# A change to a kernel

A Trainium2 kernel in raw Bass. Each change is traced through the code before it is run; then its result is given, and at the end why.

## The inputs

From the reference program:

~~~python
D_MODEL = 1024
BATCH = 1
SEQ = 256
DEPTH = 2
GRID_W = 64
CTX_LEN = 256
N_EVEN = (DEPTH + 1) // 2
N_ODD = DEPTH // 2
D_FF = 4 * D_MODEL
N_MOD = 6
EPS = 1e-6
F32 = jnp.float32
MLA_HEADS = 8
MLA_NOPE = 64
MLA_ROPE = 32
MLA_V = 64
MLA_QK = MLA_NOPE + MLA_ROPE
MLA_Q_RANK = 3 * D_MODEL // 8
MLA_KV_RANK = D_MODEL // 4
ROPE_THETA = 10000.0
Q_BLOCK = 128
GLA_HEADS = 4
GLA_DK = 64
GLA_DV = 128
GLA_GATE_RANK = 16
GLA_GATE_NORM = 16.0
GLA_CHUNK = 64
GDN_HEADS = 8
GDN_DK = 64
GDN_DV = 128
GDN_CONV = 3
GDN_CHUNK = 64
EVEN_SPLITS = (MLA_Q_RANK, MLA_KV_RANK, MLA_ROPE,
               GLA_HEADS * GLA_DK, GLA_HEADS * GLA_DK, GLA_HEADS * GLA_DV, GLA_HEADS * GLA_DV,
               2 * GLA_GATE_RANK)
EVEN_IN = 2240
MIX_WIDTH = MLA_HEADS * MLA_V + GLA_HEADS * GLA_DV
GDN_QKV = 2 * GDN_HEADS * GDN_DK + GDN_HEADS * GDN_DV
ODD_SPLITS = (GDN_QKV, GDN_HEADS * GDN_DV, 2 * GDN_HEADS, 2 * GDN_HEADS)
ODD_IN = 3104
GDN_WIDTH = GDN_HEADS * GDN_DV
ATT_HEADS = 8
def setup_inputs(seed=0):
    out = dict(first_inputs(seed))
    for name, value in second_inputs(seed + 1).items():
        if name != "x":
            out[name + "_2"] = value
    return out
def setup_inputs(seed=0):
    import zlib
    import numpy as np
    out = dict(_drawn_inputs(seed))
    spreads = {}
    factors = {'mla_q_norm': 8.0,
     'mla_kv_norm': 5.23,
     'gla_gate_bias': 3.865,
     'gla_o_norm': 3.458,
     'gdn_o_norm': 2.942,
     'conv_b_2': 25.657,
     'b_igate_2': 64.0,
     'attn_out_norm_2': 8.026,
     'mlstm_out_norm_2': 14.235}
    for name, (base, spread) in spreads.items():
        noise = np.random.default_rng([zlib.crc32(name.encode()), seed]).standard_normal(out[name].shape)
        drawn = base * np.exp(spread * noise) if base else spread * noise
        out[name] = jnp.asarray(drawn.astype(out[name].dtype))
    for name, factor in factors.items():
        out[name] = (out[name] * factor).astype(out[name].dtype)
    return out
~~~

## The kernel

This version passes the check below. Parts that the changes do not touch are left out, as marked.

~~~python
import math
from contextlib import ExitStack
import numpy as np
import concourse.bass as bass
from concourse import mybir
F32 = mybir.dt.float32
F32R = mybir.dt.float32r
I32 = mybir.dt.int32
U32 = mybir.dt.uint32
ALU = mybir.AluOpType
ACT = mybir.ActivationFunctionType
AX = mybir.AxisListType
ds = bass.ds
P = 128
D = 1024
KD = D // P
TL = 256
TC = 256
TA = TL + TC
EPS = 1e-6
PANEL = 2048
PC = PANEL // KD
# ... lines 23 to 32 left out
FFN = 2816
D_FF = 4096
# ... lines 35 to 40 left out
def small_layout():
    common = [
# ... lines 43 to 47 left out
        ("ffn_pre", 2 * KD), ("ffn_post", 2 * KD),
        ("a_log", 16), ("dt_bias", 16), ("b_ig", 8), ("b_fg", 8),
    ]
    early = [
        ("gla_f", P), ("gla_b", P), ("kpe_swap", P), ("chunk_start", TA),
        ("mla_q", TL), ("mla_qc", 1), ("kr_cos", TL), ("kr_sin", TL), ("gate_up", 4 * P), ("gate_bias", 4),
    ]
    late = [("rot", P), ("lev_f", LEVELS * 64), ("lev_b", LEVELS * 64), ("eye64", 64), ("causal", 2 * TL), ("invf", 1)]
# ... lines 56 to 63 left out
def panel_plan():
# ... lines 65 to 67 left out
    mlp = [PANEL] * (2 * D_FF // PC)
    ffn = [PANEL] * (3 * FFN // PC)
    return [first + mlp, delta + mlp, hybrid + ffn, hybrid + ffn]
PLANS = panel_plan()
PLAN = sum(PLANS, [])
def shape_constants():
# ... lines 74 to 84 left out
    c["chunk_start"] = np.broadcast_to((np.arange(TA) % CH != 0)[None, :], (P, TA))
# ... lines 86 to 122 left out
    c["causal"] = np.concatenate([np.where(s <= j + t * P, 0.0, NEG) for t in range(2)], axis=1)
# ... lines 124 to 128 left out
def layout_small(x):
# ... lines 130 to 136 left out
    gate = np.zeros((64, 2, 256), np.float32)
    gate[32:48, 0] = x["gla_gate_up"][0, 0]
    gate[48:64, 1] = x["gla_gate_up"][0, 1]
    put("gate_up", gate.reshape(64, 512))
    put("gate_bias", columns(x["gla_gate_bias"][0]))
    for name, key in (("ada_b", "ada_b"), ("b_mod", "b_mod_2"), ("norm1", "norm1_w"), ("norm2", "norm2_w"),
# ... lines 143 to 147 left out
                      ("ffn_post", "ffn_norm_post_2")):
# ... lines 149 to 163 left out
def down_panels(w):
    n = w.shape[0] // PC
    return list(w.reshape(n, 2, P, D).transpose(0, 2, 1, 3).reshape(n, P, PANEL))
def layout_panels(x):
# ... lines 168 to 171 left out
    feat = np.concatenate([cq, ckv, np.zeros((D, 32), np.float32), glow, kpe, kpe, gq, gk, gg], axis=1)
# ... lines 173 to 182 left out
    def mlp(w1, w2):
# ... lines 184 to 188 left out
    out += mlp(x["mlp_w1"][0], x["mlp_w2"][0])
    w = x["gdn_w_in"][0]
    ab = w[:, 3072:].reshape(D, 4, GDN_HEADS)[:, :, GDN_ORDER].reshape(KD, P, 32)
    out += tall(w[:, 2048:3072]) + [padded(ab.transpose(1, 0, 2).reshape(P, 256))]
    out += tall(w[:, 1024:2048]) + tall(w[:, :1024])
    out += tall(x["gdn_w_out"][0]) + mlp(x["mlp_w1"][1], x["mlp_w2"][1])
    for l in range(2):
# ... lines 196 to 198 left out
        out += tall(np.concatenate([cq, ka, qm, km, om, ki, ki, np.zeros((D, P), np.float32)], axis=1))
        out += tall(va) + tall(vm)
        small = np.concatenate([wi, im, fm, np.zeros((D, 16), np.float32)], axis=1)
# ... lines 202 to 204 left out
        gate = tall(x["w_gate_up_2"][l][:, :FFN])
        up = tall(x["w_gate_up_2"][l][:, FFN:])
        downs = down_panels(x["w_down_2"][l])
        out += [gate[0], up[0]]
        for n in range(len(downs)):
            out += gate[n + 1:n + 2] + up[n + 1:n + 2] + [downs[n]]
    assert len(out) == len(PLAN), (len(out), len(PLAN))
    return np.stack(out)
def layout_rows(x):
    return np.concatenate([w.T.reshape(N_MOD, P, D) for w in (*x["ada_w"], *x["w_mod_2"])])
def layout_conditions(x):
    c = np.stack([x["c"][0], x["c_ctx"].reshape(D), x["c_2"][0]])
    return np.ascontiguousarray(np.broadcast_to(c, (P, 3, D)))
# ... lines 218 to 225 left out
class Program:
    def __init__(self, nc, ctx, panels, rows, conditions, small, xin, pos, out):
# ... lines 228 to 233 left out
        self.wh = self.sb("w_high", [P, 2, PANEL], F32R)
        self.wl = self.sb("w_low", [P, 2, PANEL], F32R)
        assert nc.sbuf_base - self.split_at == 4 * PANEL * 4
        self.cst = self.sb("constants", [P, SMALL_CHIP])
        self.xT = self.sb("x_features", [P, KD, TA])
        self.mod1 = [self.sb(f"mod1_{l}", [P, N_MOD, 2]) for l in range(2)]
        self.mod2 = [self.sb(f"mod2_{l}", [P, N_MOD, 1]) for l in range(2)]
        self.ps = ctx.enter_context(nc.psum_tensor("banks", [P, 8, 512], F32))
# ... lines 242 to 247 left out
        self.slots = self.sb("mod_rows", [P, ROWS, D])
        self.cond = [self.sb(f"silu_condition_{v}", [P, D]) for v in range(2)]
# ... lines 250 to 262 left out
    def c(self, name):
        _, at, width = SMALL[name]
        return self.cst[:, at:at + width]
    def take(self, count, sem, per_panel, first=0):
        ms = list(range(self.m, self.m + count))
        self.m += count
        for j, m in enumerate(ms):
            self.ends[m] = (sem, first + per_panel * (j + 1))
        return ms
    def landed_count(self, m):
        return 16 * (m // RAW + 1)
    def in_loop(self, value, m, q):
        if q is None:
            return value(m)
        return q * (value(m + PER_LOOP) - value(m)) + value(m)
    def split_act(self, act, m, q=None):
# ... lines 279 to 282 left out
            act.wait_ge(sem, self.in_loop(lambda x: self.ends[x][1], m - 2, q))
        self.nc.scalar.activation(self.wh[:, m % 2, 0:width], self.raw[:, slot, 0:width],
                                  ACT.Copy).then_inc(self.w_high, 1)
    def split_dve(self, dve, m, q=None):
        slot, width = m % RAW, PLAN[m]
        dve.wait_ge(self.w_high, self.in_loop(lambda x: x + 1, m, q))
        self.nc.vector.tensor_tensor(self.wl[:, m % 2, 0:width], self.raw[:, slot, 0:width],
                                     self.wh[:, m % 2, 0:width].bitcast(F32),
                                     ALU.subtract).then_inc(self.w_split, 1)
    def split_upto(self, which, eng, m):
        while self.split_next[which] <= m:
            (self.split_act if which == "act" else self.split_dve)(eng, self.split_next[which])
            self.split_next[which] += 1
    def presplit(self, count=2):
        @self.block.scalar
        def _(act):
            self.split_upto("act", act, self.m + count - 1)
        @self.block.vector
        def _(dve):
# ... lines 302 to 314 stand in the diff
        @self.block.sync
        def _(sp):
            n = self.streamed
            while n < RAW:
                sp.dma_start(self.raw[:, n, :], self.panels[n, :, :]).then_inc(self.landed[n], 16)
                n += 1
            turns = (total - n) // RAW
            with sp.Fori(0, turns) as q:
                for s in range(n, n + RAW):
                    sp.wait_ge(self.w_split, q * RAW + (s - RAW + 1))
                    sp.dma_start(self.raw[:, s % RAW, :],
                                 self.panels[ds(q * RAW + s, 1), :, :].rearrange("a p n -> p (a n)")
                                 ).then_inc(self.landed[s % RAW], 16)
            for n in range(n + turns * RAW, total):
                sp.wait_ge(self.w_split, n - RAW + 1)
                sp.dma_start(self.raw[:, n % RAW, :], self.panels[n, :, :]).then_inc(self.landed[n % RAW], 16)
        self.streamed = total
    def silu(self, name, source, cond):
        landed, ready = self.sem(f"{name}_landed"), self.sem(f"{name}_ready")
# ... lines 334 to 342 left out
    def first_modulation(self, name, ready, mod, bias, scope):
        nc, groups = self.nc, FIRST // GROUP
        buf = self.sb(f"{name}_rows", [P, FIRST, D], ctx=scope)
        junk = self.sb(f"{name}_junk", [P, 2, D], ctx=scope)
# ... lines 347 to 369 left out
    def beside_modulation(self, name, layer, first, count, per_panel, ready, mod, bias):
# ... lines 371 to 380 left out
        def step(which, eng, p):
            if which != "dve":
                return
            if p == 0:
                for w in ready:
                    eng.wait_ge(*w)
            for i in range(p * per_panel, min((p + 1) * per_panel, count)):
                eng.wait_ge(landed[i % ROWS], 16 * (i // ROWS + 1))
                for v in range(2):
                    if i or v:
                        eng.wait_ge(done, 2 * i + v)
                    nc.vector.scalar_tensor_tensor(
                        self.slots[:, i % ROWS, :] if v else self.scratch[:], self.slots[:, i % ROWS, :], 1.0,
                        self.cond[v][:], ALU.mult, ALU.mult,
                        accum_out=mod[:, first + i, v:v + 1]).then_inc(done, 1)
                if i == count - 1:
                    eng.wait_ge(done, 2 * count)
                    part = mod[:, first:first + count, :]
                    nc.vector.tensor_tensor(part, part, spread(bias[:, first:first + count], 2, 2),
                                            ALU.add).then_inc(out, 1)
        return step, [(out, 1)]
    def modulation(self, name, layer, first, count, ready, nv, mod, bias):
# ... lines 403 to 405 left out
        halvings = D.bit_length() - 1
        sums = nv * (halvings + 1)
        steps = sums + 2
        @self.block.gpsimd
        def _(pool):
# ... lines 411 to 415 left out
            def block(q, s, target, again):
# ... lines 417 to 423 left out
                for n in range(1, halvings + 1):
                    half = D >> n
# ... lines 426 to 430 left out
                wait(sums)
# ... lines 432 to 452 left out
    def rstd(self, tmp, name, src, src_ready, groups, n, dim, matrix, bank=0, squares=None,
# ... lines 454 to 457 left out
        if squares is None:
            squares = self.sb(f"{name}_squares", [P, nb, n], ctx=tmp)
        r = self.sb(f"{name}_rstd", [P, g, n], ctx=tmp)
        root = self.sb(f"{name}_root", [P, g, n], ctx=tmp)
        sq_ready, summed, root_ready, ready = (
            self.sem(f"{name}_{s}") for s in ("squares_ready", "summed", "root_ready", "rstd_ready"))
        nbanks = (g + per_bank - 1) // per_bank
        sums = self.ps[:, bank:bank + nbanks, :].rearrange("p b n -> p (b n)")[:, 0:g * n]\
            .rearrange("p (g n) -> p g n", n=n)
        @self.block.scalar
        def _(act):
            for b in range(nb):
# ... lines 470 to 475 left out
                nc.scalar.activation(squares[:, b, :], src[:, b, :], ACT.Square).then_inc(sq_ready, 1)
            act.wait_ge(summed, 1)
            first = ACT.Sqrt if g == 1 else ACT.Ln
            nc.scalar.activation(root[:], sums, first, bias=self.c("eps"), scale=1.0 / dim).then_inc(root_ready, 1)
# ... lines 480 to 483 left out
        def _(pe):
            for i, blocks in enumerate(groups):
                for b in blocks:
                    pe.wait_ge(sq_ready, b + 1)
                    last = nc.tensor.matmul(sums[:, i, :], matrix, squares[:, b, :],
# ... lines 489 to 491 left out
        def _(dve):
            if meanwhile is not None:
# ... lines 494 to 497 left out
        return r, squares, [(ready, 1)]
    def split_blocks(self, name, a, a_ready, high, low, counts=None):
        nc = self.nc
        nb = a.shape[1]
        h_ready, ready = self.sem(f"{name}_high_ready"), self.sem(f"{name}_split_ready")
        @self.block.scalar
        def _(act):
            for k in range(nb):
                act.wait_ge(a_ready, k + 1 if counts is None else counts[k])
# ... lines 507 to 514 left out
    def norm_modulate(self, name, weight, mod, nv, shift, scale, n, high, low, ready, bank=0, work=None,
# ... lines 516 to 518 left out
        with ExitStack() as tmp:
            x = self.xT[:, :, 0:n]
            gain = self.sb(f"{name}_gain", [P, KD, nv], ctx=tmp)
            scaled, normed, high_ready, split = (self.sem(f"{name}_{s}") for s in (
                "scaled", "normed", "high_ready", "split_ready"))
            half = n // nv
            part = lambda buf, k, v: buf[:, k, v * half:(v + 1) * half]
            t = (scaled_x if scaled_x is not None else self.sb(f"{name}_scaled_x", [P, KD, n], ctx=tmp))
            def scale_x(dve, _):
                for w in ready(0) if callable(ready) else ready:
                    dve.wait_ge(*w)
                self.dve_chain.then(dve, nc.vector.scalar_tensor_tensor(
                    gain[:], mod[:, scale:scale + KD, 0:nv], 1.0, spread(weight, 2, nv), ALU.add, ALU.mult))
                for k in range(KD):
# ... lines 533 to 535 left out
                    for v in range(nv):
                        last = nc.vector.tensor_scalar(part(t, k, v), part(x, k, v), gain[:, k, v:v + 1],
                                                       None, ALU.mult)
                    last.then_inc(scaled, 1)
            r, _, r_ready = self.rstd(tmp, name, x, ready, [list(range(KD))], n, D, self.c("ones"), bank, work,
                                      meanwhile=scale_x)
            @self.block.vector
            def _(dve):
                for w in r_ready:
                    dve.wait_ge(*w)
                for step in range(KD + 1):
                    k = step
                    if k < KD:
                        dve.wait_ge(scaled, k + 1)
                        nc.vector.tensor_tensor(t[:, k, :], t[:, k, :], r[:, 0, :],
                                                ALU.mult).then_inc(normed, 1)
                    k = step - 1
# ... lines 553 to 560 left out
            def _(act):
                for k in range(KD):
                    act.wait_ge(normed, k + 1)
# ... lines 564 to 568 left out
    def linear(self, name, panels, per_panel, nblocks, product, evac, x_ready, engines=("dve", "act"),
# ... lines 570 to 573 left out
        ms = self.take(panels, done, per_panel)
# ... lines 575 to 591 left out
        def take_out(which, eng):
            for w in after:
                eng.wait_ge(*w)
            for p, m in enumerate(ms):
                self.split_upto(which, eng, min(m + 1, ms[-1]))
                if beside is not None:
# ... lines 598 to 609 left out
    def features(self, high, low, n, nk, offset):
        def product(q, m, bank):
            return self.product3(bank[:, 0:n],
                                 lambda k: self.wh[:, m % 2, offset(q, k):offset(q, k) + P],
                                 lambda k: self.wl[:, m % 2, offset(q, k):offset(q, k) + P],
                                 lambda k: high[:, k, 0:n], lambda k: low[:, k, 0:n], nk)
        return product
    def tokens(self, high, low, tiles, width, nk):
        def product(q, m, bank):
            t = q % tiles
            return self.product3(bank[:, 0:width],
                                 lambda k: high[:, k, t * P:(t + 1) * P], lambda k: low[:, k, t * P:(t + 1) * P],
                                 lambda k: self.wh[:, m % 2, k * width:(k + 1) * width],
                                 lambda k: self.wl[:, m % 2, k * width:(k + 1) * width], nk)
        return product
    def copy_out(self, target):
        def evac(q, which, eng, bank):
            dst = target(q)
            src = bank[:, 0:dst.shape[-1]]
            if which == "act":
                return self.nc.scalar.activation(dst, src, ACT.Copy)
            return self.nc.vector.tensor_copy(dst, src)
        return evac
    def add_gated(self, mod, gate, nv, n):
        half = n // nv
        def evac(q, which, eng, bank):
            for v in range(nv):
                x = self.xT[:, q, v * half:(v + 1) * half]
                last = self.nc.vector.scalar_tensor_tensor(
                    x, bank[:, v * half:(v + 1) * half], mod[:, gate + q, v:v + 1], x, ALU.mult, ALU.add)
            return last
        return evac
    def feed_forward(self, name, chunks, gated, n, high, low, a_ready, y, y_free):
# ... lines 643 to 648 stand in the diff
        first = self.m
        kinds = [("up", 0, u) for u in range(ups)]
        for c in range(chunks):
            if c + 1 < chunks:
                kinds += [("up", c + 1, u) for u in range(ups)]
            kinds += [("down", c, 0)]
        m_of = {}
        for kind, c, u in kinds:
# ... lines 657 to 663 stand in the diff
        hid = self.sb(f"{name}_hidden", [P, 2, n], ctx=tmp)
        hh = self.sb(f"{name}_hidden_h", [P, per, 2, n], F32R, ctx=tmp)
        hl = self.sb(f"{name}_hidden_l", [P, per, 2, n], F32R, ctx=tmp)
        ps = self.ps
        def pe_up(pe, cs, q=None):
            c = cs if q is None else q * per + cs
            for u in range(ups):
                self.wait_split(pe, m_of["up", cs, u], q)
                m = m_of["up", cs, u]
                if u == 0 and cs >= 1:
                    pe.wait_ge(h_ready, c)
                for b in range(2):
                    if cs == 0 and u == 0 and b == 0:
                        self.operand_wait = lambda k: pe.wait_ge(a_ready[0][0], k + 1)
                    last = self.product3(ps[:, 2 * u + b, 0:n],
                                         lambda k: self.wh[:, m % 2, k * PC + b * P:k * PC + (b + 1) * P],
                                         lambda k: self.wl[:, m % 2, k * PC + b * P:k * PC + (b + 1) * P],
# ... lines 681 to 687 stand in the diff
            pe.wait_ge(hid_ready, c + 1)
            for g in range(4):
                if cs > 0 or g >= 2:
                    pe.wait_ge(y_ready, c * 4 + (g - 1))
                for o in (2 * g, 2 * g + 1):
                    last = self.product3(ps[:, 4 + o % 4, 0:n],
                                         lambda k: self.wh[:, m % 2, k * D + o * P:k * D + (o + 1) * P],
                                         lambda k: self.wl[:, m % 2, k * D + o * P:k * D + (o + 1) * P],
                                         lambda k: hh[:, cs % per, k, :], lambda k: hl[:, cs % per, k, :], 2)
                last.then_inc(down_done, 1)
        def act_up(act, cs, q=None):
            c = cs if q is None else q * per + cs
            if cs >= 1:
                act.wait_ge(h_ready, c)
            act.wait_ge(up_done, c * ups + 1)
            nc.scalar.activation(act_buf[:], ps[:, 0:2, 0:n], ACT.Silu if gated else ACT.Relu).then_inc(r_ready, 1)
        def act_high(act, cs, q=None):
# ... lines 705 to 711 stand in the diff
            dve.wait_ge(r_ready, c + 1)
            dve.wait_ge(up_done, (c + 1) * ups)
            if cs >= 1:
                dve.wait_ge(hid_ready, c)
            if gated:
                ins = nc.vector.tensor_tensor(hid[:], act_buf[:], ps[:, 2:4, 0:n], ALU.mult)
            else:
                ins = nc.vector.scalar_tensor_tensor(hid[:], ps[:, 0:2, 0:n], 0.0, act_buf[:], ALU.max, ALU.mult)
            ins.then_inc(h_ready, 1)
        def dve_low(dve, cs, q=None):
            c = cs if q is None else q * per + cs
            dve.wait_ge(hh_ready, c + 1)
            nc.vector.tensor_tensor(hl[:, cs % per], hid[:], hh[:, cs % per].bitcast(F32),
                                    ALU.subtract).then_inc(hid_ready, 1)
        def dve_add(dve, cs, q=None, groups=range(4)):
            c = cs if q is None else q * per + cs
            for g in groups:
                dve.wait_ge(down_done, c * 4 + (g + 1))
                src, dst = ps[:, 4 + 2 * (g % 2):6 + 2 * (g % 2), 0:n], y[:, 2 * g:2 * g + 2, 0:n]
                if cs == 0:
                    ins = nc.vector.tensor_copy(dst, src)
                else:
                    dve.wait_ge(y_ready, c * 4 + (g - 3))
                    ins = nc.vector.tensor_tensor(dst, src, dst, ALU.add)
                ins.then_inc(y_ready, 1)
        def turn(body, eng):
            for j in range(per):
                body(eng, j, None)
            with eng.Fori(0, (chunks - 1) // per - 1) as q:
                for j in range(per):
                    body(eng, per + j, q)
        assert (chunks - 1) % per == 0
        def split(which, m, q):
            def go(eng):
                (self.split_act if which == "act" else self.split_dve)(eng, m, q)
            return go
        def step(which, up, high_or_low, add):
            def body(eng, cs, q):
                for u in range(1, ups):
                    split(which, m_of["up", cs + 1, u], q)(eng)
                split(which, m_of["down", cs, 0], q)(eng)
                up(eng, cs + 1, q)
                if add:
                    add(eng, cs, q, range(0, 1))
                high_or_low(eng, cs + 1, q)
                if add:
                    add(eng, cs, q, range(1, 2))
                split(which, m_of["down", cs, 0] + 1, q)(eng)
# ... lines 760 to 767 stand in the diff
                pe_down(pe, cs, q)
            turn(body, pe)
            pe_down(pe, chunks - 1)
        @self.block.scalar
        def _(act):
            self.split_upto("act", act, first + ups)
            act_up(act, 0)
            act_high(act, 0)
            turn(step("act", act_up, act_high, None), act)
            self.split_next["act"] = last_m + 1
        @self.block.vector
        def _(dve):
            for w in y_free:
                dve.wait_ge(*w)
# ... lines 782 to 792 stand in the diff
        def _(dve):
            for w in y_ready:
                dve.wait_ge(*w)
            for k in range(KD):
                for v in range(nv):
                    x = self.xT[:, k, v * half:(v + 1) * half]
                    last = nc.vector.scalar_tensor_tensor(
                        x, y[:, k, v * half:(v + 1) * half], mod[:, gate + k, v:v + 1], x, ALU.mult, ALU.add)
                last.then_inc(ready, 1)
        return [(ready, KD)]
def tall_offset(q, k):
    return k * PC + (q % 2) * P
def whole_split(pr, scope, name, a, ready, n):
    nc = pr.nc
    pr.presplit()
    high = pr.sb(f"{name}_h", [P, KD, n], F32R, ctx=scope)
    low = pr.sb(f"{name}_l", [P, KD, n], F32R, ctx=scope)
    h_ready, l_ready = pr.sem(f"{name}_high_ready"), pr.sem(f"{name}_split_ready")
    @pr.block.scalar
# ... lines 812 to 827 left out
def even_mixer(pr, high, low, a_ready, mod, tmp_a, beside):
    nc, ps, c = pr.nc, pr.ps, pr.c
    N = TA
# ... lines 831 to 836 left out
    proj = pr.linear("even_in", 7, 2, 14, pr.features(high, low, N, KD, tall_offset),
                     pr.copy_out(target), a_ready, beside=beside, rising=True)
# ... lines 839 to 842 left out
    ready = proj + vals
# ... lines 844 to 1008 left out
def mla(pr, pa, y, ready):
    nc, ps, c = pr.nc, pr.ps, pr.c
    N = TA
# ... lines 1012 to 1016 left out
    with ExitStack() as t:
        parts = {}
        for name, blocks, norm in (("cq", (0, 3), "q_norm"), ("ckv", (3, 5), "kv_norm")):
# ... lines 1020 to 1023 left out
            with ExitStack() as t2:
                r, a, r_ready = pr.rstd(t2, name, src, ready, [list(range(nb))], N, nb * P, c("ones"))
                a_ready = pr.sem(f"{name}_normed")
                @pr.block.vector
                def _(dve):
                    for w in r_ready:
                        dve.wait_ge(*w)
                    for k in range(nb):
                        nc.vector.scalar_tensor_tensor(a[:, k, :], src[:, k, :], c(norm)[:, k:k + 1], r[:, 0, :],
                                                       ALU.mult, ALU.mult).then_inc(a_ready, 1)
                parts[name] = (hi, lo, pr.split_blocks(name, a, a_ready, hi, lo))
# ... lines 1035 to 1043 left out
        def _(dve):
            r = slice(64, P)
            nc.vector.tensor_copy(kr[r, TL:TA], pa[r, 5, TL:TA])
# ... lines 1047 to 1054 left out
        pr.after_mla = (k_full, 1)
        def q_out(q, which, eng, bank):
            nc.vector.tensor_tensor(qT[:, q, 0:TL], bank[:, 0:TL], c("mla_q"), ALU.mult)
            return nc.vector.tensor_scalar(qT[:, q, TL:TA], bank[:, TL:TA], c("mla_qc"), None, ALU.mult)
        def k_out(q, which, eng, bank):
            if which == "act":
                return nc.scalar.activation(kT[0:64, q, :], bank[0:64, :], ACT.Copy)
            return nc.vector.tensor_copy(kT[0:64, q, :], bank[0:64, :])
# ... lines 1063 to 1070 left out
        ready = q_ready + k_ready + v_ready + [(k_full, 1)]
    tasks = [(i, h) for i in range(4) for h in range(MLA_HEADS)]
    with ExitStack() as t:
        att = pr.sb("mla_att", [P, 4, 512], ctx=t)
        def spec(n):
            i, h = tasks[n]
            lo = 0 if i < 2 else TL
            return dict(q=lambda: qT[:, h, i * P:(i + 1) * P], k=lambda: kT[:, h, lo:TA], keys=TA - lo,
# ... lines 1079 to 1096 left out
def attention(pr, scope, name, ntasks, spec, scale, width, ready, mask=None):
    nc, ps, c = pr.nc, pr.ps, pr.c
# ... lines 1099 to 1179 left out
def odd_mixer(pr, mod, scope, norm_w, ready):
    nc, ps, c = pr.nc, pr.ps, pr.c
    N, H = TA, GDN_HEADS
# ... lines 1183 to 1185 left out
    gate = pr.sb("odd_gate", [P, H, TL], ctx=inner)
# ... lines 1187 to 1194 left out
    high = pr.sb("a1_h", [P, KD, N], F32R, ctx=tmp_a)
    low = pr.sb("a1_l", [P, KD, N], F32R, ctx=tmp_a)
    a_ready = pr.norm_modulate("norm1_1", norm_w, mod, 2, 0, 8, N, high, low, ready, work=pre,
                               scaled_x=v_tok.rearrange("p i (k n) -> p (i k) n", n=N))
    g_ready = pr.linear("odd_g", 4, 2, 8, pr.features(high, low, TL, KD, tall_offset),
                        pr.copy_out(lambda q: gate[:, q, :]), a_ready)
    ab_ready = pr.linear("odd_ab_in", 1, 4, 4, pr.tokens(high, low, 4, 32, KD),
                         pr.copy_out(lambda q: ab[:, q, :]), g_ready)
    def conv_out(first):
        def evac(q, which, eng, bank):
            tap = lambda n: c("gdn_conv")[:, n * 16 + first + q:n * 16 + first + q + 1]
            src = bank[:, 0:N].rearrange("p (s t) -> p s t", s=2)
# ... lines 1207 to 1245 left out
    normed = pr.sem("odd_qk_normed")
    k_turned, kt_ready = pr.sem("odd_k_turned"), pr.sem("odd_k_tokens")
    with ExitStack() as t:
        r, _, r_ready = pr.rstd(t, "odd_k", pre[:, 4:8, :], [(qk_act, 1)], [[0], [1], [2], [3]], N, 1, c("block64"))
        @pr.block.vector
        def _(dve):
            for w in r_ready:
                dve.wait_ge(*w)
            nc.vector.tensor_tensor(kT[:], pre[:, 4:8, :], r[:], ALU.mult).then_inc(normed, 1)
    with ExitStack() as t:
        r, _, r_ready = pr.rstd(t, "odd_q", pre[:, 0:4, 0:TL], [(normed, 1)], [[0], [1], [2], [3]], TL, 1,
                                c("block64"), bank=4)
        @pr.block.vector
        def _(dve):
            for w in r_ready:
                dve.wait_ge(*w)
            nc.vector.scalar_tensor_tensor(qT[:], pre[:, 0:4, 0:TL], GDN_DK ** -0.5, r[:], ALU.mult, ALU.mult)\
                .then_inc(normed, 1)
    @pr.block.tensor
    def _(pe):
        pe.wait_ge(normed, 2)
# ... lines 1267 to 1317 left out
    def _(act):
        act.wait_ge(normed, 2)
# ... lines 1320 to 1356 left out
    S = pr.sb("odd_S", [P, 2, 4, P], ctx=t)
# ... lines 1358 to 1376 left out
    both = lambda d: ps[:, 4 + 2 * d:6 + 2 * d, :].rearrange("p b (s n) -> p (b s) n", n=P)
# ... lines 1378 to 1381 left out
    for u in range(STEPS):
        for n in range(TOP):
            for kind in ("t", "xy") if n else ("t",):
                for a in range(2):
                    for what in kind:
# ... lines 1387 to 1762 left out
    pr.after_rule = (u_done, 2 * STEPS)
    t.close()
    gate_ready, done = pr.sem("odd_gate_ready"), pr.sem("odd_gated")
    with ExitStack() as t:
        @pr.block.scalar
        def _(act):
            nc.scalar.activation(gate[:], gate[:], ACT.Silu).then_inc(gate_ready, 1)
        def gated(dve, _):
            dve.wait_ge(gate_ready, 1)
            dve.wait_ge(o_out, lats)
            ch.then(dve, nc.vector.scalar_tensor_tensor(gate[:], gate[:], c("gdn_o"), y[:], ALU.mult, ALU.mult))
# ... lines 1774 to 1776 left out
        def _(dve):
            for w in r_ready:
                dve.wait_ge(*w)
            for h in range(H):
                nc.vector.tensor_tensor(y[:, h, :], gate[:, h, :], r[:, h, :], ALU.mult).then_inc(done, 1)
    inner.close()
    return y, lambda k: [(done, k + 1)]
def rope_tables(pr, pos_in, cos, sin):
    nc, c, ch = pr.nc, pr.c, pr.dve_chain
    turn = 2.0 * math.pi
    c1 = 6.28125
    c2 = float(np.float32(np.round((turn - c1) * 2.0 ** 20) / 2.0 ** 20))
    c3 = turn - c1 - c2
    magic = 1.5 * 2.0 ** 23
    limit = 3.1415925
    angles_ready, ready = pr.sem("angles_ready"), pr.sem("rope_tables_ready")
    with ExitStack() as t:
        ang = pr.sb("rope_angle", [P, TL], ctx=t)
        k = pr.sb("rope_turns", [P, TL], ctx=t)
        @pr.block.vector
        def _(dve):
            dve.wait_ge(pos_in, 16)
            ch.then(dve, nc.vector.tensor_copy(k[:], pr.pos_sb[:]))
            ch.then(dve, nc.vector.tensor_scalar(ang[:], k[:], c("invf"), None, ALU.mult))
            for dst, quarter in ((sin, 0.0), (cos, 0.25)):
                ch.then(dve, nc.vector.tensor_scalar(k[:], ang[:], 1.0 / turn, quarter, ALU.mult, ALU.add))
                ch.then(dve, nc.vector.tensor_scalar(k[:], k[:], magic, None, ALU.add))
                ch.then(dve, nc.vector.tensor_scalar(k[:], k[:], magic, None, ALU.subtract))
                ch.then(dve, nc.vector.scalar_tensor_tensor(dst[:], k[:], -c1, ang[:], ALU.mult, ALU.add))
                ch.then(dve, nc.vector.scalar_tensor_tensor(dst[:], k[:], -c2, dst[:], ALU.mult, ALU.add))
                ch.then(dve, nc.vector.scalar_tensor_tensor(dst[:], k[:], -c3, dst[:], ALU.mult, ALU.add))
                ch.then(dve, nc.vector.tensor_scalar(dst[:], dst[:], quarter * turn, limit, ALU.add, ALU.min))
                last = nc.vector.tensor_scalar(dst[:], dst[:], -limit, None, ALU.max)
                last.then_inc(angles_ready, 1)
        @pr.block.scalar
        def _(act):
            act.wait_ge(angles_ready, 2)
# ... lines 1814 to 1821 stand in the diff
        @pr.block.vector
        def _(dve):
            nc.vector.tensor_tensor(gain[:], mod[:, gate:gate + KD, 0], weight, ALU.mult)
            for w in r_ready:
# ... lines 1826 to 1836 stand in the diff
    nc, ps, c, ch = pr.nc, pr.ps, pr.c, pr.dve_chain
    N = TL
    CQ, KA, QM, OM, KI = 0, 2, 6, 14, 18
    inner = ExitStack()
    pj = pr.sb("mix_proj", [P, 19, N], ctx=inner)
    vt = pr.sb("mix_v", [P, 2, 512], ctx=inner)
    vm = pr.sb("mix_vm", [P, 2, 512], ctx=inner)
    sm = pr.sb("mix_small", [P, 2, 32], ctx=inner)
    qr = pr.sb("mix_q", [P, 8, N], ctx=inner)
    tmp_a = ExitStack()
    high = pr.sb("mix_a_h", [P, KD, N], F32R, ctx=tmp_a)
    low = pr.sb("mix_a_l", [P, KD, N], F32R, ctx=tmp_a)
    a_ready = pr.norm_modulate("mix_pre", pre_w, mod, 1, 0, 8, N, high, low, ready)
    def in_out(q, which, eng, bank):
        dst, src = pj[:, q, :], bank[:, 0:N]
        if which == "act":
            return nc.scalar.activation(dst, src, ACT.Copy)
        b = q - QM
        tap = lambda n: c("conv_w")[:, l * 32 + n * 8 + b:l * 32 + n * 8 + b + 1]
# ... lines 1856 to 1864 left out
    in_ready = pr.linear("mix_in", 10, 2, 19, pr.features(high, low, N, KD, tall_offset), in_out, a_ready,
# ... lines 1866 to 1873 left out
    with ExitStack() as t:
# ... lines 1875 to 1878 left out
        a_ready = pr.sem("mix_cq_normed")
        @pr.block.vector
        def _(dve):
            for w in r_ready:
                dve.wait_ge(*w)
            for k in range(2):
                nc.vector.scalar_tensor_tensor(a[:, k, :], src[:, k, :], c("q_lat")[:, 2 * l + k:2 * l + k + 1],
                                               r[:, 0, :], ALU.mult, ALU.mult).then_inc(a_ready, 1)
        cq_ready = pr.split_blocks("mix_cq", a, a_ready, hi, lo)
# ... lines 1888 to 1924 left out
    causal = c("causal").rearrange("p (i n) -> p i n", i=2)
    i_done, i_relu, i_added, mask_ready = (pr.sem(f"index_{x}") for x in (
        "products", "relu_out", "added", "mask_ready"))
    with ExitStack() as t2:
# ... lines 1929 to 1953 left out
        def _(dve):
            ch.then(dve, nc.vector.tensor_scalar(w_idx[:], sm[:, :, 0:8], (8 * 64) ** -0.5, None, ALU.mult))
            for n, (i, h) in enumerate(tasks):
# ... lines 1957 to 1960 left out
                nc.vector.scalar_tensor_tensor(score[:, i, 0:w], relu[:, n % 2, 0:w], w_idx[:, i, h:h + 1],
                                               score[:, i, 0:w] if h else causal[:, i, 0:w],
                                               ALU.mult, ALU.add).then_inc(i_added, 1)
            dve.wait_ge(i_added, len(tasks))
            for i in range(2):
# ... lines 1966 to 1973 left out
                nc.vector.scalar_tensor_tensor(amask[:, i, 0:w], work[:, i, 0:w], NEG, causal[:, i, 0:w],
# ... lines 1975 to 1985 left out
    with ExitStack() as t2:
# ... lines 1987 to 1991 left out
        S = pr.sb("ml_scores", [P, 2, 4, N], ctx=t2)
# ... lines 1993 to 2000 left out
        def _(dve):
# ... lines 2002 to 2012 left out
            for i in range(2):
                w = (i + 1) * P
                ch.then(dve, nc.vector.tensor_tensor(W[:, i, :, 0:w], row[:, :, 0:w], spread(causal[:, i, 0:w], 1, 4),
# ... lines 2016 to 2112 left out
    with ExitStack() as t:
        r1, _, r1_ready = pr.rstd(t, "att_norm", y[:, 0:4, :], [(y_out, 2)], one, N, ATT_D, c("block64"))
        r2, _, r2_ready = pr.rstd(t, "ml_norm", y[:, 4:8, :], r1_ready, one, N, ML_D, c("ones"), bank=2)
# ... lines 2116 to 2129 left out
def build(nc, panels, rows, conditions, small, xin, pos, out):
    with ExitStack() as ctx:
        pr = Program(nc, ctx, panels, rows, conditions, small, xin, pos, out)
        const_in, late_in, x_in = (pr.sem(f"{n}_landed") for n in ("constants", "later_constants", "x"))
        ends = [sum(len(p) for p in PLANS[:i + 1]) for i in range(len(PLANS))]
        ada_b = [pr.c("ada_b")[:, l * N_MOD:(l + 1) * N_MOD] for l in range(2)]
        b_mod = [pr.c("b_mod")[:, l * N_MOD:(l + 1) * N_MOD] for l in range(2)]
        norm = lambda name, l: pr.c(name)[:, l * KD:(l + 1) * KD]
        def mixer_out(name, y, ready, mod, nv, n, scope, mod_ready=()):
            with ExitStack() as t:
                high, low, y_split = whole_split(pr, t, name, y[:, :, 0:n], ready, n)
                got = pr.linear(name, 4, 2, 8, pr.features(high, low, n, KD, tall_offset),
                                pr.add_gated(mod, 16, nv, n), y_split, engines=("dve",), after=mod_ready, rising=True)
            scope.close()
            return got
        def mlp(l, mod, nv, n, ready, mod_ready=()):
            with ExitStack() as t:
                y = pr.sb(f"mlp{l}_y", [P, KD, n], ctx=t)
                high = pr.sb(f"mlp{l}_a_h", [P, KD, n], F32R, ctx=t)
# ... lines 2149 to 2155 stand in the diff
            @pr.block.sync
            def _(sp):
                for w in ready:
                    sp.wait_ge(*w)
                sp.dma_start(out, src).then_inc(stored, 16)
                sp.wait_ge(stored, 16)
        pair = ExitStack()
        pr.scratch = pr.sb("mod_scratch", [P, D], ctx=pair)
        def layer0():
            mod = pr.mod1[0]
            silu_ready = pr.silu("c", pr.conditions[:, 0:2, :], pr.cond)
            first = ExitStack()
            load, mod_ready = pr.first_modulation("mod1_0a", silu_ready + [(const_in, 16)], mod, ada_b[0], first)
            @pr.block.sync
            def _(sp):
                load(sp, 0)
                sp.dma_start(pr.cst[:, 0:SMALL_FIRST], small[:, 0:SMALL_FIRST]).then_inc(const_in, 16)
                load(sp, 1)
                sp.dma_start(pr.xT[:], xin).then_inc(x_in, 16)
# ... lines 2175 to 2180 left out
            pr.y = pr.sb("even_y", [P, KD, TA], ctx=ab)
            pr.pa = pr.sb("even_pa", [P, 6, TA], ctx=ab)
            pr.pb_scope = ExitStack()
            pr.pb = pr.sb("even_pb", [P, 8, TA], ctx=pr.pb_scope)
            pr.gv = pr.sb("even_gv", [P, 4, 512], ctx=pr.pb_scope)
            tmp_a = ExitStack()
            high = pr.sb("a0_h", [P, KD, TA], F32R, ctx=tmp_a)
            low = pr.sb("a0_l", [P, KD, TA], F32R, ctx=tmp_a)
            a_ready = pr.norm_modulate("norm1_0", norm("norm1", 0), mod, 2, 0, 8, TA, high, low,
                                       mod_ready + [(x_in, 16)], work=pr.y, scaled_x=pr.pb)
            ready = even_mixer(pr, high, low, a_ready, mod, tmp_a, beside)
# ... lines 2192 to 2195 left out
            ready = mixer_out("even_out", pr.y, ready, mod, 2, TA, ab, rest_ready)
            mlp(0, mod, 2, TA, ready, last_ready)
        def layer1():
            @pr.block.sync
            def _(sp):
                sp.dma_start(pr.cst[:, SMALL_SHARED:SMALL_SHARED + SMALL_W - SMALL_FIRST],
# ... lines 2202 to 2209 left out
            y, ready = odd_mixer(pr, mod, scope, norm("norm1", 1), [(late_in, 16)])
            pr.modulation("mod2_0b", 2, 8, FIRST, sooner + [pr.after_rule], 1, pr.mod2[0], b_mod[0])
            ready = mixer_out("odd_out", y, ready, mod, 1, TL, scope)
            ready = mlp(1, mod, 1, TL, ready, last_ready)
            done = pr.sem("final_normed")
            with ExitStack() as t:
                x = pr.xT[:, :, 0:TL]
                r, a, r_ready = pr.rstd(t, "final", x, lambda k: [(ready[0][0], k + 1)], [list(range(KD))], TL, D, pr.c("ones"))
                @pr.block.vector
                def _(dve):
# ... lines 2220 to 2222 left out
                    nc.vector.tensor_tensor(x, x, spread(norm("final", 0), 2, TL), ALU.mult).then_inc(done, 1)
        def second(l):
# ... lines 2225 to 2231 left out
                pos_in = pr.sem("positions_landed")
                @pr.block.scalar
                def _(act):
                    act.dma_start(pr.pos_sb[:], pos).then_inc(pos_in, 16)
                ready += rope_tables(pr, pos_in, pr.cos, pr.sin)
            with ExitStack() as t:
                out_y = pr.sb("mix_out", [P, KD, TL], ctx=t)
                y = pr.sb("mix_y", [P, KD, TL], ctx=t)
                y_ready = hybrid_mixer(pr, l, mod, y, pr.cos, pr.sin, norm("mix_pre", l), ready)
                high, low, y_split = whole_split(pr, t, "mix_y", y[:], y_ready, TL)
                ready = pr.linear("mix_out", 4, 2, 8, pr.features(high, low, TL, KD, tall_offset),
                                  pr.copy_out(lambda q: out_y[:, q, :]), y_split, rising=True)
                (act_out, _), (dve_out, _) = ready
                added = post_add(pr, "mix_post", out_y[:], lambda k: [(act_out if k % 2 else dve_out, k // 2 + 1)],
                                 mod, 16, norm("mix_post", l), 4)
            with ExitStack() as t:
                y = pr.sb("ffn_y", [P, KD, TL], ctx=t)
                high = pr.sb("ffn_a_h", [P, KD, TL], F32R, ctx=t)
# ... lines 2250 to 2258 stand in the diff
        for layer in layers:
            with nc.cleanup_on_exit():
                with nc.Block() as pr.block:
                    pr.layer_m = pr.m
                    layer()
            pair.close()
            if layer is layer1:
                pr.pos_sb = pr.sb("positions", [P, TL], I32)
                pr.cos, pr.sin = pr.sb("rope_cos", [P, TL]), pr.sb("rope_sin", [P, TL])
def kernel(**inputs):
    from concourse import bacc
    from concourse.bass_utils import run_bass_kernel_spmd
    x = {name: np.asarray(value) for name, value in inputs.items()}
    residual = np.concatenate([x["x"][0], x["ctx"][0]]).reshape(TA, KD, P).transpose(2, 1, 0)
    arrays = {
        "panels": layout_panels(x),
        "rows": layout_rows(x),
        "conditions": layout_conditions(x),
# ... lines 2277 to 2281 left out
    args = [nc.dram_tensor(f"{n}_dram", a.shape, mybir.dt.from_np(a.dtype), kind="ExternalInput").ap()
            for n, a in arrays.items()]
    out = nc.dram_tensor("out_dram", (P, KD, TL), F32, kind="ExternalOutput").ap()
    build(nc, *args, out)
    got = run_bass_kernel_spmd(nc, [{f"{n}_dram": a for n, a in arrays.items()}], core_ids=[0])
    return got.results[0]["out_dram"].transpose(2, 1, 0).reshape(1, TL, D)
~~~

## The check

Each version is built for the chip and then run in the instruction-level simulator with its race detector on. The run must end, and the outputs must be finite and agree with the reference within bounds. A version can fail by a data race, a semaphore race, a deadlock, NaN or inf, wrong values, a read of memory that it has not written, or a refusal by the build. The simulator fills memory that was never written with NaN and refuses most reads of bytes that still belong to an earlier tile.

## Change 1, to the kernel above

~~~diff
--- before.py
+++ after.py
@@ -302,13 +302,13 @@
             self.split_upto("dve", dve, self.m + count - 1)
     def wait_split(self, pe, m, q=None):
         pe.wait_ge(self.w_split, self.in_loop(lambda x: x + 1, m, q))
-    def product3(self, out, sh, sl, mh, ml, nk):
+    def product3(self, out, sh, sl, mh, ml, nk, opens=True, closes=True):
         for k in range(nk):
             if self.operand_wait is not None:
                 self.operand_wait(k)
-            self.nc.tensor.matmul(out, sh(k), ml(k), start=(k == 0), stop=False)
+            self.nc.tensor.matmul(out, sh(k), ml(k), start=(opens and k == 0), stop=False)
             self.nc.tensor.matmul(out, sh(k), mh(k), start=False, stop=False)
-            last = self.nc.tensor.matmul(out, sl(k), mh(k), start=False, stop=(k == nk - 1))
+            last = self.nc.tensor.matmul(out, sl(k), mh(k), start=False, stop=(closes and k == nk - 1))
         return last
     def stream(self, end):
         total = min(end + RAW, len(PLAN))
@@ -643,6 +643,9 @@
         nc = self.nc
         ups = 2 if gated else 1
         per = PER_LOOP // (ups + 1)
+        keep = n <= 256
+        signals = 1 if keep else 4
+        sums = self.ps[:, 4:8, :].rearrange("p b (o n) -> p (b o) n", n=n) if keep else None
         up_done, down_done, r_ready, h_ready, hh_ready, hid_ready, y_ready = (
             self.sem(f"{name}_{s}") for s in ("up_products", "down_products", "activated", "hidden_ready",
                                               "hidden_high", "hidden_split", "added"))
@@ -657,7 +660,7 @@
             if kind == "up":
                 m_of[kind, c, u] = self.take(1, up_done, 1, c * ups + u)[0]
             else:
-                m_of[kind, c, u] = self.take(1, down_done, 4, 4 * c)[0]
+                m_of[kind, c, u] = self.take(1, down_done, signals, signals * c)[0]
         last_m = self.m - 1
         tmp = ExitStack()
         act_buf = self.sb(f"{name}_activated", [P, 2, n], ctx=tmp)
@@ -681,7 +684,23 @@
                                          lambda k: high[:, k, 0:n], lambda k: low[:, k, 0:n], KD)
                     self.operand_wait = None
                 last.then_inc(up_done, 1)
-        def pe_down(pe, cs, q=None):
+        def open_sums(pe):
+            zero, any_rows = self.c("causal")[0:1, TL:TL + P], self.cst[0:1, 0:512]
+            for b in range(4, 8):
+                nc.tensor.matmul(ps[:, b, :], zero, any_rows, start=True, stop=False)
+        def pe_down_kept(pe, cs, q=None):
+            c = cs if q is None else q * per + cs
+            m = m_of["down", cs, 0]
+            self.wait_split(pe, m, q)
+            pe.wait_ge(hid_ready, c + 1)
+            for o in range(KD):
+                last = self.product3(sums[:, o, :],
+                                     lambda k: self.wh[:, m % 2, k * D + o * P:k * D + (o + 1) * P],
+                                     lambda k: self.wl[:, m % 2, k * D + o * P:k * D + (o + 1) * P],
+                                     lambda k: hh[:, cs % per, k, :], lambda k: hl[:, cs % per, k, :], 2,
+                                     opens=False, closes=(cs == chunks - 1))
+            last.then_inc(down_done, 1)
+        def pe_down_added(pe, cs, q=None):
             c = cs if q is None else q * per + cs
             m = m_of["down", cs, 0]
             self.wait_split(pe, m, q)
@@ -705,7 +724,7 @@
             c = cs if q is None else q * per + cs
             act.wait_ge(h_ready, c + 1)
             if cs >= per:
-                act.wait_ge(down_done, c * 4 + 4 * (1 - per))
+                act.wait_ge(down_done, c * signals + signals * (1 - per))
             nc.scalar.activation(hh[:, cs % per], hid[:], ACT.Copy).then_inc(hh_ready, 1)
         def dve_up(dve, cs, q=None):
             c = cs if q is None else q * per + cs
@@ -760,8 +779,11 @@
                 if add:
                     add(eng, cs, q, range(2, 4))
             return body
+        pe_down = pe_down_kept if keep else pe_down_added
         @self.block.tensor
         def _(pe):
+            if keep:
+                open_sums(pe)
             pe_up(pe, 0)
             def body(pe, cs, q):
                 pe_up(pe, cs + 1, q)
@@ -782,11 +804,14 @@
             self.split_upto("dve", dve, first + ups)
             dve_up(dve, 0)
             dve_low(dve, 0)
-            turn(step("dve", dve_up, dve_low, dve_add), dve)
-            dve_add(dve, chunks - 1)
+            turn(step("dve", dve_up, dve_low, None if keep else dve_add), dve)
+            if not keep:
+                dve_add(dve, chunks - 1)
             self.split_next["dve"] = last_m + 1
         tmp.close()
-        return [(y_ready, 4 * chunks)]
+        if keep:
+            return sums, [(down_done, chunks)]
+        return y, [(y_ready, 4 * chunks)]
     def add_feed_forward(self, name, y, y_ready, mod, gate, nv, n):
         nc, ready, half = self.nc, self.sem(f"{name}_added_to_x"), n // nv
         @self.block.vector
@@ -1814,8 +1839,9 @@
             nc.scalar.activation(sin[:], sin[:], ACT.Sin).then_inc(ready, 1)
             nc.scalar.activation(cos[:], cos[:], ACT.Sin).then_inc(ready, 1)
     return [(ready, 2)]
-def post_add(pr, name, y, y_ready, mod, gate, weight, bank, squares=None):
+def post_add(pr, name, y, y_ready, mod, gate, weight, bank, squares=None, scaled=None):
     nc, ready, normed = pr.nc, pr.sem(f"{name}_added_to_x"), pr.sem(f"{name}_normed")
+    scaled = y if scaled is None else scaled
     with ExitStack() as t:
         r, _, r_ready = pr.rstd(t, name, y, y_ready, [list(range(KD))], TL, D, pr.c("ones"), bank, squares)
         gain = pr.sb(f"{name}_gain", [P, KD], ctx=t)
@@ -1826,11 +1852,12 @@
                 dve.wait_ge(*w)
             for step in range(KD + 1):
                 if step < KD:
-                    nc.vector.tensor_tensor(y[:, step, :], y[:, step, :], r[:, 0, :], ALU.mult).then_inc(normed, 1)
+                    nc.vector.tensor_tensor(scaled[:, step, :], y[:, step, :], r[:, 0, :],
+                                            ALU.mult).then_inc(normed, 1)
                 if step:
                     k, x = step - 1, pr.xT[:, step - 1, 0:TL]
                     dve.wait_ge(normed, step)
-                    nc.vector.scalar_tensor_tensor(x, y[:, k, :], gain[:, k:k + 1], x, ALU.mult,
+                    nc.vector.scalar_tensor_tensor(x, scaled[:, k, :], gain[:, k:k + 1], x, ALU.mult,
                                                    ALU.add).then_inc(ready, 1)
     return [(ready, KD)]
 def hybrid_mixer(pr, l, mod, y, cos, sin, pre_w, ready):
@@ -2149,7 +2176,7 @@
                 low = pr.sb(f"mlp{l}_a_l", [P, KD, n], F32R, ctx=t)
                 a_ready = pr.norm_modulate(f"norm2_{l}", norm("norm2", l), mod, nv, 24, 32, n, high, low,
                                            lambda k: [(ready[0][0], k + 1)], bank=4, scaled_x=y)
-                y_ready = pr.feed_forward(f"mlp{l}", D_FF // 256, False, n, high, low, a_ready, y, [])
+                y, y_ready = pr.feed_forward(f"mlp{l}", D_FF // 256, False, n, high, low, a_ready, y, [])
                 return pr.add_feed_forward(f"mlp{l}", y, y_ready + list(mod_ready), mod, 40, nv, n)
         def store(ready, src):
             stored = pr.sem("out_stored")
@@ -2250,9 +2277,9 @@
                 low = pr.sb("ffn_a_l", [P, KD, TL], F32R, ctx=t)
                 a_ready = pr.norm_modulate("ffn_pre", norm("ffn_pre", l), mod, 1, 24, 32, TL, high, low,
                                            lambda k: [(added[0][0], k + 1)] + rest_ready, bank=4, scaled_x=y)
-                y_ready = pr.feed_forward("ffn", FFN // 256, True, TL, high, low, a_ready, y, [])
-                ready = post_add(pr, "ffn_post", y[:], lambda k: [(y_ready[0][0], y_ready[0][1] - 3 + k // 2)],
-                                 mod, 40, norm("ffn_post", l), 0, pr.xT[:, :, TL:TA])
+                sums, sums_ready = pr.feed_forward("ffn", FFN // 256, True, TL, high, low, a_ready, y, [])
+                ready = post_add(pr, "ffn_post", sums, sums_ready, mod, 40, norm("ffn_post", l), 0,
+                                 pr.xT[:, :, TL:TA], scaled=y)
             if l == 1:
                 store(ready, pr.xT[:, :, 0:TL])
         layers = [layer0, layer1, lambda: second(0), lambda: second(1)]
~~~

### Trace

1. The hunks, in order.
 - `product3`: gains `opens` and `closes`, which gate `start` and `stop`.
 - `feed_forward` head: `keep = n <= 256`, `signals`, and `sums`, a view of PSUM banks 4..7 as [P, 8, 256].
 - `take` for down panels: `signals` increments per chunk of `down_done`.
 - New `open_sums` (four matmuls, banks 4..7, `start=True`), new `pe_down_kept`, and the old body renamed `pe_down_added`.
 - `act_high`: its `down_done` count is scaled by `signals`.
 - PE block: `open_sums(pe)` goes before `pe_up(pe, 0)`.
 - DVE block: `dve_add` is dropped when kept; the return value becomes a pair.
 - `post_add`: separate `scaled` target.
 - Callers in `mlp` and `second` take the pair.

2. Which calls take the new path? `mlp(0, ...)` has n = TA = 512, so keep is False, signals = 4 and `sums` is None. `pe_down_added` and `dve_add` stay, and `y` comes back. `act_high` waits for c*4 + 4*(1-per), as before. `mlp(1, ...)` has n = TL = 256 and takes the kept path; so do both ffn calls. Layer 0 is unchanged in effect.

3. Shapes of `sums`: each bank holds 512 fp32, giving two groups of 256. `sums[:, o, :]` is bank 4 + o//2, columns (o%2)*256 onward. Each output lies within one bank, and the view merges b (step 512) with o (step 256, count 2) evenly. This closes.

4. Do the flags sum correctly? `first_mm` clears the bits of a whole bank, so a `start` per half-bank would damage its neighbour. Here one 512-wide matmul per bank opens it and sets all columns, and every later product has `opens=False`. Chunks 0..15 accumulate. Chunk 15 is issued by `pe_down(pe, chunks - 1)` with cs = 15 and closes; inside `turn`, cs stays below 15 and never closes. For ffn, chunks = 11 and cs = 10 closes. On the chip this is sound.

5. Is the opening value zero? `causal` columns TL..TL+127 are block t = 1, with values 0 where s <= j + 128. On partition 0, s runs 0..127, so all are 0.0. `cst[0:1, 0:512]` comes from the constants DMA `small[:, 0:SMALL_FIRST]`; the layout of those columns is partly left out, but they are finite constants. Zero times finite gives zero. `causal` is a late constant, landed by `late_in`, which layer 1's first norm waits on. PE consumes that norm's result long before the mlp. Both operands are plain F32 with one partition, in SBUF, and the output is PSUM: legal for TensorE. This closes.

6. Counts on `down_done` when kept: one increment per chunk. Panel ends are c + 1 through `take(1, down_done, 1, c)`. `act_high` for c = per waits per + 1 - per = 1, that is chunk 0's down, which last read `hh[:, 0]`. In the loop, c = q*per + cs gives c + 1 - per. `split_act` takes its release from `ends` by linear step, and the step is now per per turn. `hl` is written by DVE after `hh_ready`, which follows the same wait. These agree.

7. Removing `dve_add` also removes the PE waits on `y_ready`. Those protected banks 4..7 against DVE reads between chunks, and none remain. The consumers wait `(down_done, chunks)`, i.e. 16 or 11, all products done.

8. Now the placement of `open_sums`. Who used banks 4..7 just before? In `mlp`, `norm_modulate(f"norm2_{l}", ..., bank=4, scaled_x=y)` calls `rstd` with bank 4. There g = 1 and n = 256, so its `sums` is bank 4, columns 0..255. PE writes it with `nc.tensor.matmul(sums[:, i, :], matrix, squares[:, b, :],` for b = 0..7, and the last raises `summed`. ACT then runs `act.wait_ge(summed, 1)` and `nc.scalar.activation(root[:], sums, first, bias=...)`, reading bank 4.

9. What does PE wait for after those eight matmuls? The next PE code is the feed-forward tensor block: `if keep: open_sums(pe)`. The function holds no `wait_ge`. Its first instruction is `nc.tensor.matmul(ps[:, 4, :], zero, any_rows, start=True, stop=False)`, on the bank ACT is about to read. The three lines left out after the `rstd` matmul stand between its argument list and the vector block, where the rest of the call, the `summed` increment and a decorator belong. The other `norm_modulate` blocks printed are for DVE and ACT.

10. Could some other wait order it? In the earlier version PE's next work was `pe_up(pe, 0)`, which begins with `wait_split` and then `operand_wait`, a wait on `a_ready` k + 1. That operand is built from `r`, made from `root`, so it implied ACT's read was finished; bank 4 was then first written in `pe_down`. Now `open_sums` precedes both waits. `root_ready` is not waited on by PE in any printed line. The PE queue orders `open_sums` only after the `rstd` matmuls, not after the ACT read that follows them.

11. Run it for layer 1. The eighth `rstd` matmul completes and `summed` = 1. PE's next matmul writes bank 4, all 128 partitions, while ACT starts its Sqrt read of the same bank and the same bytes. Nothing orders the pair. The Trainium skill's PSUM page says a TensorE write and a ScalarE read on one bank and quadrant at once is a collision with wrong data. If the write lands first, ACT reads 0 and the root becomes sqrt(eps), which would also spoil values. The ordering fault itself is there on every schedule.

12. Remaining places. The ffn norm also has `bank=4`, so the same race recurs in `second`. Banks 5..7 were used by the earlier mixers; their evacuation feeds xT, whose squares PE waited for through `sq_ready`, so those that feed it are ordered.

13. `post_add`: ACT squares read PSUM `sums` into `xT[:, :, TL:TA]`, and `bank` 0 is used for the norm. The up products in banks 0..3 are all read before the last hidden, hence before `down_done` = 11. DVE writes `scaled` = y with one PSUM input and one SBUF input, after `r_ready`. `normed` guards the second op. `add_feed_forward` reads `y[:, k, ...]` from PSUM with x in SBUF: legal. No fault here.

14. Weighing: sums, counts and consumers hold. The fault found is the unguarded opening of bank 4 against ACT's read of the norm sum, met first in layer 1's mlp. The race detector is expected to report it before any output comparison. Wrong values are the second possibility.

Verdict before the run: it fails with a data race (chance of passing: 5 in 100).

### Result

The version failed with a data race.

~~~text
PsumBankConflict: PSUM bank conflict (core 0): Activation READ(banks) and the earlier PE WRITE(banks) both use PSUM bank 4, partitions 0-31, and nothing orders them: the earlier instruction is PE instruction #6434 and engine Activation is only synchronized with PE instructions through #6433.
Prior Instruction I-11450 :  PE Matmult out=[dt.float32@banks_set+2048:[[4096, 128], [1, 512]]] in=[dt.float32@constants_set:[[3321, 1], [1, 512]], dt.float32@constants_set+2356:[[3321, 1], [1, 128]]] start_tensor_calc=True stop_tensor_calc=False tile_size=(32, 128) tile_position=(0, 0) 
Current Instruction I-11353 : ACT Activation wait:S[norm2_1_summed]>=1 out=[dt.float32@norm2_1_root_set:[[256, 128], [1, 256]]] in=[dt.float32@banks_set+2048:[[4096, 128], [1, 256]], dt.float32@constants_set:[[3321, 128], [1, 1]], 0.0009765625, 0] func=ActivationFunctionType.Sqrt  update:S[norm2_1_root_ready]++1
~~~

## Why change 1 failed

Another version passed the same check. Against the failing version:

~~~diff
--- before.py
+++ after.py
@@ -686,7 +686,9 @@
                 last.then_inc(up_done, 1)
         def open_sums(pe):
             zero, any_rows = self.c("causal")[0:1, TL:TL + P], self.cst[0:1, 0:512]
-            for b in range(4, 8):
+            for b in (5, 6, 7, 4):
+                if b == 4:
+                    pe.wait_ge(a_ready[0][0], 1)
                 nc.tensor.matmul(ps[:, b, :], zero, any_rows, start=True, stop=False)
         def pe_down_kept(pe, cs, q=None):
             c = cs if q is None else q * per + cs
@@ -698,7 +700,7 @@
                                      lambda k: self.wh[:, m % 2, k * D + o * P:k * D + (o + 1) * P],
                                      lambda k: self.wl[:, m % 2, k * D + o * P:k * D + (o + 1) * P],
                                      lambda k: hh[:, cs % per, k, :], lambda k: hl[:, cs % per, k, :], 2,
-                                     opens=False, closes=(cs == chunks - 1))
+                                     opens=False, closes=(cs == chunks - 1 and o % 2 == 1))
             last.then_inc(down_done, 1)
         def pe_down_added(pe, cs, q=None):
             c = cs if q is None else q * per + cs
~~~

The norm before the feed-forward runs with `bank=4`. PE's last matmul there raises `summed`, and ACT, after `act.wait_ge(summed, 1)`, reads bank 4 into `root`. Change 1 put `open_sums(pe)` ahead of `pe_up(pe, 0)` with no wait. Its first matmul, `ps[:, b, :]` with b = 4 and `start=True`, starts at element 4 × 512 = 2048, the offset of both accesses in the message. ACT is synchronized with PE only through #6433, likely the norm's last matmul. The opening matmul is #6434, so it can land before or during the Sqrt read.

The repair opens banks 5, 6 and 7 first, then executes `pe.wait_ge(a_ready[0][0], 1)` before bank 4. That operand is computed from `r`, hence from `root`, so the wait proves the read has ended. The first hunk alone cures the fault. The narrower `closes` does not touch this pair.

The deciding rule comes from the message and the PSUM skill page: a TensorE write and a ScalarE read of one bank and quadrant must be ordered. The page says the chip does not arbitrate, returns wrong data and raises `PSUM_COLLISION`. Even without an overlap in time, a write landing first replaces the sum of squares by zero. A chip would be harmed too.

The trace in hindsight. The forecast was right, by the right cause. Steps 9 to 11 decided it: no wait before `open_sums`, and the protecting waits sit later, in `pe_up`. Step 4 checked only that `cs` closes at the last chunk; it did not ask about even `o` ending a group before odd `o` writes the same bank, which the second hunk changes. The skill page says `last_mm` has no observable effect; the checker's view of it alone is not run. Step 12's claim on banks 5 to 7 partly rested on left-out lines of `linear` and the mixers; the passing version still opens those without a wait, which supports it in the simulator only. The recurrence in `second` was not reached; the passing version waits there too.

To carry over. When a change moves a matmul that opens a PSUM bank ahead of the waits that used to precede the bank's first write, find the bank's last reader on another engine and check that PE waits for something computed from that read.
